# A change to a kernel

A Trainium2 kernel in raw Bass for eight cores. Each change is traced through the code before it is run; then its result is given, and at the end why.

## The inputs

From the reference program:

~~~python
D_MODEL = 1024
BATCH = 8
SEQ = 4096
DEPTH = 1
GRID_W = 64
CTX_LEN = 256
FOURIER_WIDTH = D_MODEL // 2
FOURIER_GROUPS = 4
FOURIER_GROUP_DIM = FOURIER_WIDTH // FOURIER_GROUPS
LRU_WIDTH = D_MODEL
LRU_HEADS = 8
LRU_HEAD_DIM = LRU_WIDTH // LRU_HEADS
LRU_CONV_W = 4
LRU_C = 8.0
N_DIR = 2
D_FF = 2816
N_MOD = 6
RMS_EPS = 1e-6
IN_WIDTH = FOURIER_WIDTH + 2 * LRU_WIDTH + 2 * D_MODEL
def setup_inputs(seed: int = 0) -> dict:
    key = jax.random.key(seed)
    ks = jax.random.split(key, 24)
    f32 = jnp.float32
    L, D, R, F = DEPTH, D_MODEL, LRU_WIDTH, FOURIER_WIDTH
    def nrm(k, shape, scale):
        return jax.random.normal(k, shape, f32) * scale
    a_target = jax.random.uniform(ks[12], (L, N_DIR, R), f32, 0.9, 0.999)
    sig = a_target ** (1.0 / LRU_C)
    lru_lambda = jnp.log(sig) - jnp.log1p(-sig)
    return {
        "x": nrm(ks[0], (BATCH, SEQ, D), 1.0),
        "c": nrm(ks[1], (BATCH, D), 1.0),
        "ctx": nrm(ks[2], (BATCH, CTX_LEN, D), 1.0),
        "c_ctx": nrm(ks[3], (D,), 1.0),
        "mod_w": nrm(ks[4], (L, D, N_MOD * D), 0.5 * D ** -0.5),
        "mod_b": nrm(ks[5], (L, N_MOD * D), 0.02),
        "norm1_g": 1.0 + nrm(ks[6], (L, D), 0.02),
        "norm2_g": 1.0 + nrm(ks[7], (L, D), 0.02),
        "w_in": nrm(ks[8], (L, D, IN_WIDTH), D ** -0.5),
        "lru_conv_w": nrm(ks[9], (L, LRU_CONV_W, R), LRU_CONV_W ** -0.5),
        "lru_conv_b": nrm(ks[10], (L, R), 0.02),
        "lru_ga_w": nrm(ks[11], (L, N_DIR, LRU_HEADS, LRU_HEAD_DIM, LRU_HEAD_DIM), LRU_HEAD_DIM ** -0.5),
        "lru_ga_b": nrm(ks[13], (L, N_DIR, R), 0.02),
        "lru_gx_w": nrm(ks[14], (L, N_DIR, LRU_HEADS, LRU_HEAD_DIM, LRU_HEAD_DIM), LRU_HEAD_DIM ** -0.5),
        "lru_gx_b": nrm(ks[15], (L, N_DIR, R), 0.02),
        "lru_lambda": lru_lambda,
        "w_fourier": nrm(ks[16], (L, F, D), F ** -0.5),
        "w_lru_out": nrm(ks[17], (L, R, D), R ** -0.5),
        "w_o": nrm(ks[18], (L, D, D), D ** -0.5),
        "ffn_w_up": nrm(ks[19], (L, D, 2 * D_FF), D ** -0.5),
        "ffn_conv_w": nrm(ks[20], (L, 3, 3, 2 * D_FF), 1.0 / 3.0),
        "ffn_conv_b": nrm(ks[21], (L, 2 * D_FF), 0.02),
        "ffn_w_down": nrm(ks[22], (L, D_FF, D), D_FF ** -0.5),
        "final_g": 1.0 + nrm(ks[23], (D,), 0.02),
    }
~~~

## The kernel

This version passes the check below. Parts that the changes do not touch are left out, as marked.

~~~python
import itertools
import numpy as np
import ml_dtypes
import concourse.bass as bass
import concourse.mybir as mybir
from concourse.bass_utils import run_bass_kernel_spmd
AF = mybir.ActivationFunctionType
ALU = mybir.AluOpType
F32 = mybir.dt.float32
BF16 = mybir.dt.bfloat16
SB_BASE = 16640
SB_END = 229344
NTOK = 4096
D = 1024
NCTX = 256
DFF = 2816
EPS = 1e-6
YSCALE = float(1.0 / np.sqrt(4096.0 * 128.0))
NB = 8
class Q:
    def __init__(self, e, passed):
        self.e = e
        self.passed = passed
    def wait_ge(self, sem, v):
        if v > 0 and self.passed.get(sem, 0) < v:
            self.passed[sem] = v
            self.e.wait_ge(SEM[sem], v)
SEM = {}
def build_program():
    nc = bass.Bass("TRN2", target_bir_lowering=False)
    def din(name, shape, dt=F32):
        return nc.dram_tensor(name, list(shape), dt, kind="ExternalInput").ap()
# ... lines 33 to 61 left out
    out_d = nc.dram_tensor("out", [NTOK, D], F32, kind="ExternalOutput").ap()
    win_s = nc.dram_tensor("win_s", [18, 128, 2048], BF16, kind="Internal").ap()
    wf_s = nc.dram_tensor("wf_s", [4, 128, 1024], BF16, kind="Internal").ap()
    wr_s = nc.dram_tensor("wr_s", [4, 128, 2048], BF16, kind="Internal").ap()
    wo_s = nc.dram_tensor("wo_s", [4, 128, 2048], BF16, kind="Internal").ap()
    wu_s = nc.dram_tensor("wu_s", [22, 128, 2048], BF16, kind="Internal").ap()
    wd_s = nc.dram_tensor("wd_s", [2, 128, 22, 512], BF16, kind="Internal").ap()
    x1_s = nc.dram_tensor("x1_s", [NTOK, D], F32, kind="Internal").ap()
    ps = [nc.alloc_psum_tensor(f"ps{i}", [128, 512], F32) for i in range(8)]
    class Alloc:
        def __init__(self, off):
            self.off = off
        def __call__(self, name, shape, dtype):
            n = 2 if dtype == BF16 else 4
            for d in shape[1:]:
                n *= d
            off, self.off = self.off, self.off + (n + 63) // 64 * 64
            assert self.off <= SB_END, (name, self.off)
            return nc.alloc_sbuf_tensor_at(name, list(shape), dtype, offset=off)
# ... lines 81 to 98 left out
    FBQ = sb("FBQ", [128, 44, 4], F32)
    I32 = sb("I32", [128, 32], BF16)
    small = sb("small", [128, 64], F32)
    SEL = sb("SEL", [2, 128], F32)
    EPS_AP = sb("EPS_AP", [128, 1], F32)
    QUARTER = sb("QUARTER", [128, 1], F32)
    G2ROW = sb("G2ROW", [128, D], F32)
    FGROW = sb("FGROW", [128, D], F32)
# ... lines 107 to 109 left out
    GA = sb("GA", [128, 2048], BF16)
    GX = sb("GX", [128, 2048], BF16)
    DYN = (sb.off + 63) // 64 * 64
    ZX_OFF = DYN
    Y_OFF = ZX_OFF + 65664
    ZF_OFF = Y_OFF + 32768
    T_OFF = ZF_OFF + 32768
    ZX = Alloc(ZX_OFF)("ZX", [128, 8, 4100], BF16)
    Y = Alloc(Y_OFF)("Y", [128, 4, 4096], BF16)
    ZF = Alloc(ZF_OFF)("ZF", [128, 32, 512], BF16)
# ... lines 120 to 134 left out
    for n in names:
        SEM[n] = nc.alloc_semaphore(name=n)
    passed = {k: {} for k in ("pe", "act", "dve", "pool", "sp")}
    def stage(pe=None, act=None, dve=None, pool=None, sp=None):
        with nc.Block() as block:
            if pe:
                @block.tensor
                def _(e):
                    pe(Q(e, passed["pe"]))
            if act:
                @block.scalar
                def _(e):
                    act(Q(e, passed["act"]))
            if dve:
                @block.vector
                def _(e):
                    dve(Q(e, passed["dve"]))
            if pool:
                @block.gpsimd
                def _(e):
                    pool(Q(e, passed["pool"]))
            if sp:
                @block.sync
                def _(e):
                    sp(Q(e, passed["sp"]))
    def act_norm_stats(q, i, xt, junk):
        e, sc = q.e, small[:, (2 * i) % 64:(2 * i) % 64 + 2]
        e.activation(out=junk[:], in_=xt, func=AF.Square, accum_out=sc[:, 0:1]).then_inc(SEM["n_sum"], 1)
        q.wait_ge("n_sum", i + 1)
        e.activation(out=sc[:, 1:2], in_=sc[:, 0:1], func=AF.Sqrt, bias=EPS_AP[:, 0:1], scale=1.0 / D).then_inc(SEM["n_rms"], 1)
    def dve_norm_scale(q, i, xt, xs):
        e, sc = q.e, small[:, (2 * i) % 64:(2 * i) % 64 + 2]
        q.wait_ge("n_rms", i + 1)
        e.reciprocal(out=sc[:, 1:2], in_=sc[:, 1:2]).then_inc(SEM["n_rcp"], 1)
        q.wait_ge("n_rcp", i + 1)
        q.wait_ge("n_tr", 2 * (i - 1))
        e.tensor_scalar(out=xs[i % 2][:], in0=xt, scalar1=sc[:, 1:2], scalar2=None, op0=ALU.mult).then_inc(SEM["n_xs"], 1)
    def pe_norm_transpose(q, i, xs, banks):
        e = q.e
        q.wait_ge("n_xs", i + 1)
        for half in range(2):
            q.wait_ge("n_eva" if half == 0 else "n_evd", i)
            for c in range(4):
                kc = half * 4 + c
                ins = e.transpose(ps[banks[half]][:, c * 128:(c + 1) * 128], xs[i % 2][:, kc * 128:(kc + 1) * 128], identf[:])
            ins.then_inc(SEM["n_tr"], 1)
    def act_norm_evict(q, i, scol, bcol, dst, bank):
        q.wait_ge("n_tr", 2 * i + 1)
        for kc in range(4):
            ins = q.e.activation(out=dst(kc), in_=ps[bank][:, kc * 128:(kc + 1) * 128], func=AF.Identity,
                                 bias=bcol[:, kc:kc + 1], scale=scol[:, kc:kc + 1])
        ins.then_inc(SEM["n_eva"], 1)
    def dve_norm_evict(q, i, scol, bcol, dst, bank):
        q.wait_ge("n_tr", 2 * i + 2)
        for kc in range(4, 8):
            ins = q.e.tensor_scalar(out=dst(kc), in0=ps[bank][:, (kc - 4) * 128:(kc - 3) * 128], scalar1=scol[:, kc:kc + 1],
                                    scalar2=bcol[:, kc:kc + 1], op0=ALU.mult, op1=ALU.add)
        ins.then_inc(SEM["n_evd"], 1)
    al = Alloc(ZX_OFF)
    MW = al("MW", [128, 8, 6144], BF16)
    MROW = Alloc(ZF_OFF)("MROW", [2, 6144], F32)
    al = Alloc(T_OFF)
    MBROW = al("MBROW", [2, 6144], F32)
    CV = al("CV", [128, 8, 2], F32)
    SCB = al("SCB", [128, 8, 2], BF16)
    FGT = al("FGT", [2, D], F32)
# ... lines 201 to 203 left out
    def sp_mod(q):
        e = q.e
        for dst, src in ((identf, idf_d), (identb, idb_d), (cc, cc_d), (n1g, n1g_d), (n2g, n2g_d), (lcw, lcw_d), (lcb, lcb_d),
                         (gab, gab_d), (gxb, gxb_d), (cneg, lam_d), (I32, i32_d), (FBQ, fbq_d)):
            e.dma_start(out=dst[:], in_=src).then_inc(SEM["consts"], 16)
        e.dma_start(out=CV[:], in_=cvec_d).then_inc(SEM["modin"], 16)
        e.dma_start(out=MBROW[:], in_=modb_d).then_inc(SEM["modin"], 16)
        q.wait_ge("sel", 3)
        e.dma_start(out=FGT[0:1, :], in_=fg_d).then_inc(SEM["fgt"], 16)
    def pool_mod(q):
        e = q.e
        for i in range(6):
            e.dma_start(out=MW[:, :, i * 1024:(i + 1) * 1024], in_=modw_v[:, :, i * 1024:(i + 1) * 1024]).then_inc(SEM[f"mw{i}"], 16)
        e.dma_start(out=GA[:], in_=ga_d).then_inc(SEM["gates"], 16)
        e.dma_start(out=GX[:], in_=gx_d).then_inc(SEM["gates"], 16)
        for m in range(18):
            e.dma_start(out=win_s[m].rearrange("p (kc c) -> p kc c", c=256), in_=win_v[m]).then_inc(SEM[f"cv_win{m // 4}"], 16)
    def act_mod(q):
        e = q.e
        q.wait_ge("modin", 32)
        e.activation(out=SCB[:], in_=CV[:], func=AF.Silu).then_inc(SEM["silu"], 1)
        for r, row in enumerate((G1ROW, G2ROW, FGROW)):
            for hc in range(2):
                q.wait_ge("rowmm", 2 * r + hc + 1)
                e.activation(out=row[:, hc * 512:(hc + 1) * 512], in_=ps[3 + hc][:], func=AF.Copy).then_inc(SEM["rowcp"], 1)
        q.wait_ge("consts", 192)
        e.activation(out=cneg[:], in_=cneg[:], func=AF.Exp, scale=-1.0).then_inc(SEM["lamt"], 1)
        q.wait_ge("lamt", 1)
        e.activation(out=cneg[:], in_=cneg[:], func=AF.Ln, bias=1.0).then_inc(SEM["lamt"], 1)
# ... lines 233 to 252 left out
    def dve_mod(q):
# ... lines 254 to 273 left out
        q.wait_ge("lamt", 2)
        e.tensor_scalar(out=cnegh[:], in0=cneg[:], scalar1=-4.0, scalar2=None, op0=ALU.mult).then_inc(SEM["lamt"], 1)
        q.wait_ge("lamt", 3)
        e.tensor_scalar(out=cneg[:], in0=cneg[:], scalar1=-8.0, scalar2=None, op0=ALU.mult)
# ... lines 278 to 280 left out
    XA = [Alloc(Y_OFF + i * 16384)(f"XA{i}", [128, 4, D], F32) for i in range(2)]
    al = Alloc(T_OFF)
    WA = al("WA", [128, 6, 8, 256], BF16)
    HL = [al(f"HL{i}", [128, 8, 512], BF16) for i in range(2)]
    JUNK = al("JUNK", [128, D], BF16)
    XS = [al(f"XS{i}", [128, D], F32) for i in range(2)]
    ZXC = Alloc(ZF_OFF)("ZXC", [128, 8, 260], BF16)
    al = Alloc(ZX_OFF)
# ... lines 289 to 294 left out
    def ctx_dst(j):
        return lambda kc: HL[0][:, kc, j * 128:(j + 1) * 128]
    def gate_slot(h):
        return h // 2, 4 + h // 2, slice((h % 2) * 256, (h % 2) * 256 + 256)
    def sp_ctx(q):
        e = q.e
        e.dma_start(out=XA[0][:, 0:2, :], in_=ctx_d.rearrange("(j p) d -> p j d", p=128)).then_inc(SEM["ctx"], 16)
        q.wait_ge("cv_win0", 64)
        q.wait_ge("cv_win1", 64)
        e.dma_start(out=WA[:].rearrange("p m kc c -> p m (kc c)"), in_=win_s[0:6].rearrange("m p f -> p m f")).then_inc(SEM["wa"], 16)
# ... lines 305 to 384 left out
    def pool_ctx(q):
        q.wait_ge("c_u", 32)
        q.e.tensor_copy(out=kUB[:], in_=kU[:]).then_inc(SEM["c_ub"], 1)
    stage(pe_ctx, act_ctx, dve_ctx, pool_ctx, sp_ctx)
    x_v = x_d.rearrange("(b j p) d -> b p j d", p=128, j=4)
    N_A = 2
    def a_dst(blk, j):
        return lambda kc: HL[blk % 2][:, kc, j * 128:(j + 1) * 128]
    def sp_a(q):
        for blk in range(NB):
            if blk >= 2:
                q.wait_ge("n_xs", N_A + 4 * (blk - 2) + 4)
            q.e.dma_start(out=XA[blk % 2][:], in_=x_v[blk]).then_inc(SEM[f"xa{blk % 2}"], 16)
    def pe_a_prep(q, blk, j):
        pe_norm_transpose(q, N_A + 4 * blk + j, XS, (0, 1))
# ... lines 400 to 482 left out
    def pool_a(q):
# ... lines 484 to 494 left out
        for hc in range(2):
            for m in range(11):
                e.dma_start(out=wd_s[hc][:, 2 * m:2 * m + 2, :], in_=wd_v[hc][:, 2 * m:2 * m + 2, :]).then_inc(SEM["cv_wd"], 16)
    stage(pe_a, act_a, dve_a, pool_a, sp_a)
    al = Alloc(T_OFF)
    CSB = [al(f"CSB{i}", [128, 16, 512], BF16) for i in range(3)]
    PQB = [al(f"PQB{i}", [128, 512], BF16) for i in range(2)]
    CS2 = al("CS2", [128, 32, 2], BF16)
    def sp_f(q):
        e = q.e
        e.dma_start(out=CS2[:], in_=cs2_d).then_inc(SEM["cst"], 16)
        for r in range(16):
            if r >= 3:
                q.wait_ge("f_mm", 4 * (r - 2))
            e.dma_start(out=CSB[r % 3][:], in_=cs_d[r // 2, r % 2]).then_inc(SEM[f"cs{r % 3}"], 16)
# ... lines 510 to 545 left out
        def mirror(ev):
            kb, g = ev // 4, ev % 4
            k0, s0 = kb * 256, 1 if kb == 0 else 0
            lo, hi = 4096 - k0 - 255, 4096 - k0 - s0
            q.wait_ge("f_cc", ev + 1)
            e.activation(out=Y[:, g, lo:hi + 1][:, ::-1], in_=ps[5 + 2 * (ev % 2)][:, s0:256], func=AF.Copy, scale=YSCALE).then_inc(SEM["f_ya"], 1)
# ... lines 552 to 565 left out
    def dve_f(q):
        e = q.e
        for ev in range(32):
            kb, g = ev // 4, ev % 4
            q.wait_ge("f_cc", ev + 1)
            e.tensor_scalar(out=Y[:, g, kb * 256:kb * 256 + 256], in0=ps[4 + 2 * (ev % 2)][:, 0:256], scalar1=YSCALE, scalar2=None, op0=ALU.mult).then_inc(SEM["f_yd"], 1)
        for g in range(4):
            ev = 32 + g
            q.wait_ge("f_cc", ev + 1)
            e.tensor_scalar(out=Y[:, g, 2048:2049], in0=ps[4 + 2 * (ev % 2)][:, 0:1], scalar1=YSCALE, scalar2=None, op0=ALU.mult).then_inc(SEM["f_yd"], 1)
    stage(pe_f, act_f, dve_f, None, sp_f)
    al = Alloc(ZF_OFF)
    LU = al("LU", [128, 4096], F32)
    LUB = al("LUB", [128, 4096], BF16)
    LH1 = al("LH1", [128, 4096], F32)
    LSET = [(al(f"LR{i}", [128, 1024], F32), al(f"LI{i}", [128, 1024], F32), al(f"LA{i}", [128, 1024], F32)) for i in range(3)]
    LHB = al("LHB", [128, 1024], F32)
    LCAR = al("LCAR", [128, 16], F32)
    LDG = al("LDG", [128, 2, 4, 128], BF16)
    TH, TW, NH = 1024, 512, 4
    def dirs(h):
        return (0, 1) if h % 2 == 0 else (1, 0)
    def quarters(d):
        return list(range(NH)) if d == 0 else list(range(NH - 1, -1, -1))
    def conv_order(h):
        return list(range(NH)) if h == 0 else quarters(dirs(h - 1)[1])
    def segs(h):
        return [(di, d, oi, hf) for di, d in enumerate(dirs(h)) for oi, hf in enumerate(quarters(d))]
    def conv_at(h, hf):
        return 4 * h + conv_order(h).index(hf)
    def pe_l_conv(q, h, pos):
        e, hf = q.e, conv_order(h)[pos]
        q.wait_ge("l_dg", h + 1)
        q.wait_ge("zxpad", 2)
        for s in range(2):
            ti = 2 * hf + s
            c = 8 * h + 2 * pos + s
            q.wait_ge("l_u", c - 3)
            for k in range(4):
                ins = e.matmul(ps[4 + c % 4][:], lhsT=LDG[:, h % 2, k, :], rhs=ZX[:, h, ti * TW + k:ti * TW + k + TW], start=k == 0, stop=k == 3)
            ins.then_inc(SEM["l_cmm"], 1)
    def act_l_conv(q, h, pos):
        e, hf = q.e, conv_order(h)[pos]
        if h > 0:
            q.wait_ge("l_bu", 8 * (h - 1) + 4 + pos + 1)
        for s in range(2):
            ti = 2 * hf + s
            c = 8 * h + 2 * pos + s
            q.wait_ge("l_cmm", c + 1)
            q.wait_ge("l_ub", 4 * (h - 1) + 4)
            e.activation(out=LU[:, ti * TW:(ti + 1) * TW], in_=ps[4 + c % 4][:], func=AF.Identity, bias=lcb[:, h:h + 1]).then_inc(SEM["l_u"], 1)
# ... lines 617 to 714 left out
        def diag(h):
            q.wait_ge("l_cmm", 8 * (h - 1))
            e.tensor_tensor(out=LDG[:, h % 2], in0=identb[:].unsqueeze(1).broadcast_to([128, 4, 128]),
                            in1=lcw[:, h, :].unsqueeze(2).broadcast_to([128, 4, 128]), op=ALU.mult).then_inc(SEM["l_dg"], 1)
        def cast(h, pos):
            hf = conv_order(h)[pos]
            q.wait_ge("l_u", 8 * h + 2 * pos + 2)
            if h > 0:
                q.wait_ge("l_gmm", 4 * (8 * (h - 1) + 4 + pos) + 4)
            e.tensor_copy(out=LUB[:, hf * TH:(hf + 1) * TH], in_=LU[:, hf * TH:(hf + 1) * TH]).then_inc(SEM["l_ub"], 1)
# ... lines 725 to 731 left out
    al = Alloc(ZF_OFF)
    XQ = [al(f"XQ{i}", [128, D], F32) for i in range(6)]
    HLB = [al(f"HLB{i}", [128, 8, 512], BF16) for i in range(2)]
    MG = al("MG", [128, 8, 512], BF16)
    GT = [al(f"GT{i}", [128, 512], F32) for i in range(2)]
    XSB = [al(f"XSB{i}", [128, D], F32) for i in range(2)]
    JUNKB = al("JUNKB", [128, D], BF16)
    NSB = min(8, (SB_END - al.off) // 4096)
    assert NSB >= 6, NSB
    RB = [al(f"rb{i}", [128, 2048], BF16) for i in range(NSB)]
    al = Alloc(ga_off)
    SG = [al(f"SG{i}", [128, 512], F32) for i in range(4)]
    N_B = N_A + 32
# ... lines 745 to 750 left out
    NPB = len(panels)
    b_src = {"win": win_s, "wf": wf_s, "wr": wr_s, "wo": wo_s}
    def xq_slot(kind, blk, j):
        order = j if (kind == "norm" and blk == 0) else (4 + 8 * (blk - 1) + j if kind == "norm" else 8 + 8 * blk + j)
        if kind == "res" and blk == 7:
            order = 4 + 8 * 7 + j
        return order
    def sp_b(q):
# ... lines 759 to 781 left out
        def store(blk, j):
            o = xq_slot("res", blk, j)
            q.wait_ge("b_x1", 8 * blk + 2 * j + 2)
            stores[o % 6] += 1
            for rp in range(2):
                for cp in range(2):
                    e.dma_start(out=x1_q[4 * blk + j, rp, cp], in_=XQ[o % 6][64 * rp + cp:64 * rp + 64:2, :]).then_inc(SEM[f"x1st{o % 6}"], 16)
        load(4)
        for blk in range(NB):
            for p in range(NPB):
# ... lines 792 to 806 left out
                n = 1024 if src == "wf" else 2048
                e.dma_start(out=RB[k % NSB][:, 0:n], in_=b_src[src][m]).then_inc(SEM[f"w{k % NSB}"], 16)
                if p == 11 and blk + 1 < NB:
                    load(4 + 8 * blk + 4)
# ... lines 811 to 819 left out
    def b_panel(q, blk, p):
        k = NPB * blk + p
        q.wait_ge(f"w{k % NSB}", 16 * (k // NSB + 1))
        return RB[k % NSB]
    def pe_b(q):
# ... lines 825 to 871 left out
    def b_dst(blk, j):
        return lambda kc: HLB[blk % 2][:, kc, j * 128:(j + 1) * 128]
    def act_b(q):
        e = q.e
        def stats(blk, j):
            o = xq_slot("norm", blk, j)
            q.wait_ge(f"xq{o % 6}", 16 * (o // 6 + 1))
            act_norm_stats(q, N_B + 4 * blk + j, XQ[o % 6][:], JUNKB)
        def finish(blk, j):
            act_norm_evict(q, N_B + 4 * blk + j, S1[:, 0, :], B1[:, 0, :], b_dst(blk, j), 0)
# ... lines 882 to 902 left out
    def dve_b(q):
        e = q.e
        def scale(blk, j):
            o = xq_slot("norm", blk, j)
            dve_norm_scale(q, N_B + 4 * blk + j, XQ[o % 6][:], XSB)
        def finish(blk, j):
            dve_norm_evict(q, N_B + 4 * blk + j, S1[:, 0, :], B1[:, 0, :], b_dst(blk, j), 1)
# ... lines 910 to 912 left out
        for blk in range(NB):
# ... lines 914 to 919 left out
            for m in range(8):
# ... lines 921 to 928 left out
                e.tensor_tensor(out=MG[:, m, :], in0=sa[:], in1=sr[:], op=ALU.add).then_inc(SEM["b_mg"], 1)
                if blk + 1 < NB:
                    if 2 <= m < 6:
                        scale(blk + 1, m - 2)
                    if 3 <= m < 7:
                        finish(blk + 1, m - 3)
            for j in range(4):
# ... lines 936 to 938 left out
                for hc in range(2):
# ... lines 940 to 945 left out
                    e.tensor_tensor(out=xr[:, hs], in0=xr[:, hs], in1=GT[hc][:], op=ALU.add).then_inc(SEM["b_x1"], 1)
    stage(pe_b, act_b, dve_b, None, sp_b)
    PL = 17 * 33
    RGP = 4
    al = Alloc(g_off)
    FCQ = al("FCQ", [128, 44, 64], BF16)
    H2 = al("H2", [128, 8, 2112], BF16)
    pb_off = al.off
    PB = al("PB", [128, 22, 2048], BF16)
    U = al("U", [128, 2, 4, PL], BF16)
    RG = [al(f"rgn{i}", [128, 2048], BF16) for i in range(RGP)]
    WUP = [t[:].rearrange("p (kc c) -> p kc c", c=256) for t in RG]
    WDP = [t[:].rearrange("p (kc c) -> p kc c", c=512) for t in RG]
    dn_off = al.off
    UT = [al(f"UT{i}", [128, 2, 4, PL], BF16) for i in range(2)]
    P = [al(f"P{i}", [128, 4, 512], BF16) for i in range(2)]
    GTG = [al(f"GTG{i}", [128, 512], F32) for i in range(2)]
    DG = [al(f"DG{i}", [128, 64, 32], BF16) for i in range(3)]
    dn_end = al.off
    al = Alloc(pb_off)
    XP = [al(f"XP{i}", [128, D], F32) for i in range(17)]
    JUNKP = al("JUNKP", [128, D], BF16)
    XSP = [al(f"XSP{i}", [128, D], F32) for i in range(2)]
    assert al.off <= dn_off - RGP * 4096
    al = Alloc(dn_off)
    XN = [al(f"XN{i}", [128, D], F32) for i in range(2)]
    XSN = [al(f"XSN{i}", [128, D], F32) for i in range(2)]
    XR = [al(f"XR{i}", [128, D], F32) for i in range(5)]
    JUNKN = al("JUNKN", [128, D], BF16)
    DT = [al(f"DT{i}", [128, 512], F32) for i in range(2)]
    SOUT = small
    NT = 17
    def x1_rows(half, n):
        if n < 16:
            q_, iq = n // 4, n % 4
            r0 = q_ * 1024 + (16 * half + 4 * iq) * 32
            return [(0, 128, r0)]
        rp, i = (0, 16) if half == 0 else (1, 15)
        return [(32 * cp, 32, (2 * rp + cp) * 1024 + i * 32) for cp in range(2)]
    def npart(n):
        return 128 if n < 16 else 64
    out_v = out_d.rearrange("(i rp j cp) d -> rp cp i j d", rp=2, j=32, cp=2)
    def h_buffers(half, n):
        if half == 0:
            return XP[n], XSP[n % 2], JUNKP
        return XN[n % 2], XSN[n % 2], JUNKN
    def h_loaded(q, half, n):
        if half == 0:
            q.wait_ge(f"xp{n // 4}", 64 if n < 16 else 32)
        else:
            q.wait_ge(f"xn{n % 2}", 16 * (n // 2) + 16 * len(x1_rows(half, n)))
    def h_stats(q, half, n):
        e, t, k = q.e, NT * half + n, npart(n)
        sc = small[0:k, (2 * t) % 32:(2 * t) % 32 + 2]
        x, _, junk = h_buffers(half, n)
        h_loaded(q, half, n)
        q.wait_ge("h_xs", t - 8)
        e.activation(out=junk[0:k, :], in_=x[0:k, :], func=AF.Square, accum_out=sc[:, 0:1]).then_inc(SEM["h_sum"], 1)
        q.wait_ge("h_sum", t + 1)
        e.activation(out=sc[:, 1:2], in_=sc[:, 0:1], func=AF.Sqrt, bias=EPS_AP[0:k, 0:1], scale=1.0 / D).then_inc(SEM["h_rms"], 1)
    def h_scale(q, half, n):
        e, t, k = q.e, NT * half + n, npart(n)
        sc = small[0:k, (2 * t) % 32:(2 * t) % 32 + 2]
        x, xs, _ = h_buffers(half, n)
        q.wait_ge("h_rms", t + 1)
        e.reciprocal(out=sc[:, 1:2], in_=sc[:, 1:2]).then_inc(SEM["h_rcp"], 1)
        q.wait_ge("h_rcp", t + 1)
        q.wait_ge("h_tr", 2 * (t - 1))
        e.tensor_scalar(out=xs[0:k, :], in0=x[0:k, :], scalar1=sc[:, 1:2], scalar2=None, op0=ALU.mult).then_inc(SEM["h_xs"], 1)
    def h_transpose(q, half, n, banks, after):
        e, t, k = q.e, NT * half + n, npart(n)
        xs = h_buffers(half, n)[1]
        q.wait_ge("h_xs", t + 1)
        for hv in range(2):
            q.wait_ge("h_eva" if hv == 0 else "h_evd", after + 1)
            for c in range(4):
                kc = hv * 4 + c
                ins = e.transpose(ps[banks[hv]][:, c * 128:c * 128 + k], xs[0:k, kc * 128:(kc + 1) * 128], identf[0:k, 0:k])
            ins.then_inc(SEM["h_tr"], 1)
    def h_evict_act(q, half, n, bank):
        t, k = NT * half + n, npart(n)
        q.wait_ge("h_tr", 2 * t + 1)
        for kc in range(4):
            ins = q.e.activation(out=H2[:, kc, n * 128:n * 128 + k], in_=ps[bank][:, kc * 128:kc * 128 + k], func=AF.Identity,
                                 bias=B2[:, kc:kc + 1], scale=S2[:, kc:kc + 1])
        ins.then_inc(SEM["h_eva"], 1)
    def h_evict_dve(q, half, n, bank):
        t, k = NT * half + n, npart(n)
        q.wait_ge("h_tr", 2 * t + 2)
        for kc in range(4, 8):
            ins = q.e.tensor_scalar(out=H2[:, kc, n * 128:n * 128 + k], in0=ps[bank][:, (kc - 4) * 128:(kc - 4) * 128 + k], scalar1=S2[:, kc:kc + 1],
                                    scalar2=B2[:, kc:kc + 1], op0=ALU.mult, op1=ALU.add)
        ins.then_inc(SEM["h_evd"], 1)
    def first_banks(n):
        return (4, 5) if n % 2 == 0 else (6, 7)
    def down_banks(u):
        return [4 * (u % 2) + j for j in range(4)]
    def norm_tiles(u):
        return [2 * u, 2 * u + 1] + ([16] if u == 7 else [])
    def u_use(s, k):
        return 9 * s + k
    def u_done(q, use):
        if use >= 0:
            if use % 2 == 0:
                q.wait_ge("u_act", use // 2 + 1)
            else:
                q.wait_ge("u_dve", (use + 1) // 2)
    def u_evict(q, s, k, copy):
        half = s // 22
        use = u_use(s, k)
        bank = ps[use % 4]
        q.wait_ge("u_mm", use + 1)
        q.wait_ge("u_dma", 256 * s)
        q.wait_ge("u_pad", 1 if half == 0 else 2)
# ... lines 1060 to 1070 left out
    def sp_g(q):
        e = q.e
        for n in range(NT):
            for p0, k, r0 in x1_rows(0, n):
                e.dma_start(out=XP[n][p0:p0 + k, :], in_=x1_s[r0:r0 + k, :]).then_inc(SEM[f"xp{n // 4}"], 16)
        ring = []
        def panel(src, freed):
            k = len(ring)
            if k >= RGP:
                q.wait_ge(*ring[k - RGP])
            ring.append(freed)
            return k
        def up_panel(half, cp, wi):
            m = wi * 11 + cp
            s = 22 * half + 2 * cp + 1
            k = panel(None, ("u_mm", u_use(s, 8) + 1))
            if half == 0:
                q.wait_ge("cv_wu", 352)
            e.dma_start(out=RG[k % RGP][:], in_=wu_s[m]).then_inc(SEM[f"w{k % RGP}"], 16)
        def down_panel(half, u, g):
            nc_ = min(4, 22 - 4 * g)
            k = panel(None, ("d_mm", 22 * (8 * half + u) + 4 * g + nc_))
            q.wait_ge("cv_wd", 352)
            e.dma_start(out=WDP[k % RGP][:, 0:nc_, :], in_=wd_s[u % 2][:, 4 * g:4 * g + nc_, :]).then_inc(SEM[f"w{k % RGP}"], 16)
        def turn_u(s):
            for k in range(9):
                u_done(q, u_use(s, k))
            q.wait_ge("v_mm", 8 * (s - 1))
            if s == 22:
                down_over(q)
            for g in range(4):
                for p in range(4):
                    e.dma_start(out=UT[s % 2][32 * p:32 * p + 32, :, g, :], in_=U[32 * g:32 * g + 32, :, p, :]).then_inc(SEM["u_dma"], 16)
        def turn_p(s):
            c = s % 22
            q.wait_ge("v_p", 4 * s + 4)
            if s == 0:
                q.wait_ge("h_eva", NT)
                q.wait_ge("h_evd", NT)
            if c == 0:
                q.wait_ge("d_mm", 176 * (s // 22))
            for g in range(4):
                for p in range(4):
                    e.dma_start(out=PB[32 * g:32 * g + 32, c, 512 * p:512 * p + 512], in_=P[s % 2][32 * p:32 * p + 32, g, :]).then_inc(SEM[f"p_dma{s % 2}"], 16)
        for half in range(2):
            for wi in range(2):
                up_panel(half, 0, wi)
            for c in range(22):
                s = 22 * half + c
                if c % 2 == 1 and c < 21:
                    for wi in range(2):
                        up_panel(half, c // 2 + 1, wi)
# ... lines 1123 to 1125 left out
            for g in range(4):
                down_panel(half, 0, g)
            turn_p(22 * half + 21)
            for u in range(8):
                for g in range(4 if u == 0 else 0, 6):
                    down_panel(half, u, g)
    w_used = [(NPB * NB - i + NSB - 1) // NSB for i in range(RGP)]
    def ring_wait(q, k):
        q.wait_ge(f"w{k % RGP}", 16 * (w_used[k % RGP] + k // RGP + 1))
    def up_ring(half, cp, wi):
        return (22 + 48) * half + 2 * cp + wi
    def down_ring(half, u, g):
        return (22 + 48) * half + 22 + 6 * u + g
    def pe_g(q):
        e = q.e
        def up(s):
            half, c = s // 22, s % 22
            for k in range(9):
                use = u_use(s, k)
                if use >= 4:
                    u_done(q, use - 4)
                if half == 1 and use < u_use(22, 4):
                    q.wait_ge("d_og", 4 * 7)
                if c == 0:
                    n = 2 * NT if half == 1 else (4 * (k % 4) + 4 if k < 8 else NT)
                    q.wait_ge("h_eva", n)
                    q.wait_ge("h_evd", n)
                for wi in ((k // 4,) if k < 8 else (0, 1)):
                    r = up_ring(half, c // 2, wi)
                    ring_wait(q, r)
                    w = WUP[r % RGP]
                    for kc in range(8):
                        if k < 8:
# ... lines 1159 to 1161 left out
                        ins = e.matmul(o, lhsT=w[:, kc, (c % 2) * 128:(c % 2) * 128 + 128], rhs=rhs, start=kc == 0, stop=kc == 7)
                ins.then_inc(SEM["u_mm"], 1)
        def conv(s):
            half = s // 22
            q.wait_ge("u_dma", 256 * (s + 1))
            if s == 22:
                q.wait_ge("d_og", 4 * 8)
            for g in range(4):
                for wi in range(2):
                    q.wait_ge("v_dg", 2 * s + wi + 1)
                    n = 4 * s + g - 2
                    q.wait_ge("v_gelu" if wi == 0 else "v_p", n + 1)
                    ut = UT[s % 2][:, wi, g, :].rearrange("p (i j) -> p i j", j=33)
                    for nb in range(4):
# ... lines 1176 to 1178 left out
                                       lhsT=DG[(2 * s + wi) % 3][:, m0:m0 + 4, :].rearrange("p o c -> p (o c)"),
                                       rhs=ut[:, a:a + 16, b:b + 32], start=nb == 0, stop=nb == 3)
                    ins.then_inc(SEM["v_mm"], 1)
        def down(half, u):
            tg = u // 2
            todo = norm_tiles(u) if half == 0 else []
            marks = {11 + 4 * i: n for i, n in enumerate(todo)}
            q.wait_ge("d_og", 4 * (8 * half + u - 1))
            if half == 0 and u > 0:
                q.wait_ge("h_eva", NT + norm_tiles(u - 1)[-1] + 1)
                q.wait_ge("h_evd", NT + norm_tiles(u - 1)[-1] + 1)
            if u == 0:
                for k in range(9):
                    u_done(q, u_use(22 * half + 21, k))
                q.wait_ge("p_dma0", 256 * 11 * (half + 1))
            for c in range(22):
                if u == 0 and c == 21:
                    q.wait_ge("p_dma1", 256 * 11 * (half + 1))
                elif u == 0 and c == 1:
                    q.wait_ge("p_dma1", 256 * (11 * (half + 1) - 1))
                r = down_ring(half, u, c // 4)
                ring_wait(q, r)
                for j in range(4):
                    t = 4 * tg + j
                    ins = e.matmul(ps[down_banks(u)[j]][:], lhsT=PB[:, c, t * 128:(t + 1) * 128], rhs=WDP[r % RGP][:, c % 4, :], start=c == 0, stop=c == 21)
                ins.then_inc(SEM["d_mm"], 1)
                if c in marks:
                    n = marks[c]
                    if u == 0:
                        q.wait_ge("v_gelu", 88)
                        q.wait_ge("v_p", 88)
                    else:
                        q.wait_ge("d_og", 4 * u)
                    h_transpose(q, 1, n, down_banks(u + 1)[0:2], NT + n - 1)
        for n in range(NT):
            h_transpose(q, 0, n, first_banks(n), n - 2)
        for half in range(2):
            for c in range(22):
                up(22 * half + c)
# ... lines 1218 to 1222 left out
    def out_tile(half, j):
        return 16 * half + j
    def down_over(q):
        q.wait_ge("o_out", 16)
        for i in range(5):
            q.wait_ge(f"os{i}", 64 * len([t for t in range(16) if t % 5 == i]))
    def act_g(q):
        e = q.e
        def copy(dst, src):
            return e.activation(out=dst, in_=src, func=AF.Copy)
        def ends(half, u):
            for j in range(4):
                t = out_tile(half, 4 * (u // 2) + j)
                sc = SOUT[:, 32 + (2 * t) % 32:32 + (2 * t) % 32 + 2]
                q.wait_ge("d_x1", 4 * (8 * half + u) + j + 1)
                q.wait_ge("o_out", t - 8)
                e.activation(out=JUNKN[:], in_=XR[t % 5][:], func=AF.Square, accum_out=sc[:, 0:1]).then_inc(SEM["o_sum"], 1)
                q.wait_ge("o_sum", t + 1)
                e.activation(out=sc[:, 1:2], in_=sc[:, 0:1], func=AF.Sqrt, bias=EPS_AP[:, 0:1], scale=1.0 / D).then_inc(SEM["o_rms"], 1)
        for n in range(NT):
            h_stats(q, 0, n)
            if n > 0:
                h_evict_act(q, 0, n - 1, first_banks(n - 1)[0])
        h_evict_act(q, 0, NT - 1, first_banks(NT - 1)[0])
        for half in range(2):
            for c in range(23):
                s = 22 * half + c
                if c < 22:
                    for k in range(9):
                        if u_use(s, k) % 2 == 0:
                            u_evict(q, s, k, copy).then_inc(SEM["u_act"], 1)
                if c > 0:
                    s -= 1
                    for g in range(4):
                        n = 4 * s + g
                        q.wait_ge("v_mm", 2 * n + 1)
                        q.wait_ge("v_p", n - 1)
                        if s == 22:
                            down_over(q)
                        e.activation(out=GTG[n % 2][:], in_=ps[4 + 2 * (g % 2)][:], func=AF.Gelu_apprx_tanh, bias=FBQ[:, s % 22, g:g + 1]).then_inc(SEM["v_gelu"], 1)
            if half == 0:
                q.wait_ge("v_mm", 8 * 22)
                for u in range(8):
                    for n in norm_tiles(u):
                        h_stats(q, 1, n)
                    for n in norm_tiles(u):
                        h_evict_act(q, 1, n, down_banks(u + 1)[0])
                    if u >= 2 and u % 2 == 0:
                        ends(half, u - 1)
                ends(half, 7)
            else:
                for u in range(1, 8, 2):
                    ends(half, u)
    def dve_g(q):
        e = q.e
        def copy(dst, src):
            return e.tensor_copy(out=dst, in_=src)
        def residual(half, u):
            hc = u % 2
            hs = slice(hc * 512, (hc + 1) * 512)
            for j in range(4):
                o = 4 * (8 * half + u) + j
                t = out_tile(half, 4 * (u // 2) + j)
                q.wait_ge("d_mm", 22 * (8 * half + u) + 22)
                q.wait_ge("d_x1", o - 1)
                e.tensor_tensor(out=DT[o % 2][:], in0=ps[down_banks(u)[j]][:], in1=G2ROW[:, hs], op=ALU.mult).then_inc(SEM["d_og"], 1)
                q.wait_ge("d_og", o + 1)
                q.wait_ge(f"xr{t % 5}", 16 * (t // 5 + 1))
                e.tensor_tensor(out=XR[t % 5][:, hs], in0=XR[t % 5][:, hs], in1=DT[o % 2][:], op=ALU.add).then_inc(SEM["d_x1"], 1)
        def ends(half, u):
            for j in range(4):
                t = out_tile(half, 4 * (u // 2) + j)
                rc = SOUT[:, 32 + (2 * t) % 32 + 1:32 + (2 * t) % 32 + 2]
                q.wait_ge("o_rms", t + 1)
                e.reciprocal(out=rc, in_=rc).then_inc(SEM["o_rcp"], 1)
                q.wait_ge("o_rcp", t + 1)
                e.scalar_tensor_tensor(out=XR[t % 5][:], in0=XR[t % 5][:], scalar=rc, in1=FGROW[:], op0=ALU.mult, op1=ALU.mult).then_inc(SEM["o_out"], 1)
        for n in range(NT):
            h_scale(q, 0, n)
            if n > 0:
                h_evict_dve(q, 0, n - 1, first_banks(n - 1)[1])
        h_evict_dve(q, 0, NT - 1, first_banks(NT - 1)[1])
        for half in range(2):
            for c in range(23):
                s = 22 * half + c
                if c < 22:
                    for k in range(9):
                        if u_use(s, k) % 2 == 1:
                            u_evict(q, s, k, copy).then_inc(SEM["u_dve"], 1)
                if c > 0:
                    s -= 1
                    for g in range(4):
                        n = 4 * s + g
                        q.wait_ge("v_mm", 2 * n + 2)
                        q.wait_ge("v_gelu", n + 1)
                        if s == 22:
                            down_over(q)
                        if s >= 2:
                            q.wait_ge(f"p_dma{s % 2}", 256 * (s // 2))
                        e.scalar_tensor_tensor(out=P[s % 2][:, g, :], in0=ps[5 + 2 * (g % 2)][:], scalar=FBQ[:, 22 + s % 22, g:g + 1], in1=GTG[n % 2][:],
                                               op0=ALU.add, op1=ALU.mult).then_inc(SEM["v_p"], 1)
            for u in range(8):
                if u > 0:
                    residual(half, u - 1)
                if half == 0:
                    for n in norm_tiles(u):
                        h_scale(q, 1, n)
                        h_evict_dve(q, 1, n, down_banks(u + 1)[1])
                if u >= 2 and u % 2 == 0:
                    ends(half, u - 1)
            residual(half, 7)
            ends(half, 7)
    def pool_g(q):
# ... lines 1336 to 1338 left out
        q.wait_ge("taps", 16)
        def diag(s, wi):
            d = 2 * s + wi
            q.wait_ge("v_mm", 8 * ((d - 3) // 2) + (7 if d % 2 == 1 else 8))
            e.tensor_tensor(out=DG[d % 3][:], in0=I32[:].unsqueeze(1).broadcast_to([128, 64, 32]),
                            in1=FCQ[:, 2 * (s % 22) + wi, :].unsqueeze(2).broadcast_to([128, 64, 32]), op=ALU.mult).then_inc(SEM["v_dg"], 1)
        def next_norm(n):
            if n >= 2:
                q.wait_ge("h_xs", NT + n - 1)
                q.wait_ge("h_sum", NT + n - 1)
            for p0, k, r0 in x1_rows(1, n):
                e.dma_start(out=XN[n % 2][p0:p0 + k, :], in_=x1_s[r0:r0 + k, :]).then_inc(SEM[f"xn{n % 2}"], 16)
        def residual_in(half, j):
            t = out_tile(half, j)
            if t >= 5:
                q.wait_ge(f"os{t % 5}", 64 * (t // 5))
            p0, k, r0 = x1_rows(half, j)[0]
            e.dma_start(out=XR[t % 5][:], in_=x1_s[r0:r0 + 128, :]).then_inc(SEM[f"xr{t % 5}"], 16)
        def result(half, j):
            t = out_tile(half, j)
            ch, iq = j // 4, j % 4
            q.wait_ge("o_out", t + 1)
            for i in range(4):
                e.dma_start(out=out_v[ch // 2, ch % 2, 16 * half + 4 * iq + i], in_=XR[t % 5][32 * i:32 * i + 32, :]).then_inc(SEM[f"os{t % 5}"], 16)
        for half in range(2):
# ... lines 1364 to 1370 left out
                    q.wait_ge("u_dma", 256 * 22)
                    e.memset(U[:, :, 2:4, 33 * 16:33 * 17], 0.0).then_inc(SEM["u_pad"], 1)
            q.wait_ge("v_mm", 8 * 22 * (half + 1))
            q.wait_ge("v_p", 4 * 22 * (half + 1))
            for sl in range(2):
                q.wait_ge(f"p_dma{sl}", 256 * 11 * (half + 1))
            if half == 0:
                next_norm(0)
                next_norm(1)
            for j in range(5):
                residual_in(half, j)
            for u in range(8):
                if half == 0 and u > 0:
                    for n in norm_tiles(u):
                        next_norm(n)
                if u >= 2 and u % 2 == 0:
                    for j in range(4):
                        result(half, 4 * (u // 2 - 1) + j)
                    for j in range(4):
                        if 4 * (u // 2) + 1 + j < 16:
                            residual_in(half, 4 * (u // 2) + 1 + j)
# ... lines 1392 to 1397 left out
_CONSTS = {}
def _consts():
# ... lines 1400 to 1403 left out
    k = np.arange(2048, dtype=np.int64)
    ang = 2.0 * np.pi * ((n[:, None] * k[None, :]) % 4096).astype(np.float64) / 4096.0
    C = np.cos(ang).astype(np.float32)
    S = np.sin(ang).astype(np.float32)
# ... lines 1408 to 1413 left out
    c = np.arange(128, dtype=np.int64)
    a2 = 2.0 * np.pi * ((c[:, None] * c[None, :]) % 128).astype(np.float64) / 128.0
    _CONSTS["cc"] = np.concatenate([np.cos(a2), -np.sin(a2), np.sin(a2)], axis=1).astype(np.float32).astype(bf)
    _CONSTS["identf"] = np.eye(128, dtype=np.float32)
    _CONSTS["identb"] = np.eye(128, dtype=np.float32).astype(bf)
    _CONSTS["i32"] = np.tile(np.eye(32, dtype=np.float32), (4, 1)).astype(bf)
    return _CONSTS
def _patch_taps(w):
    w = w.reshape(3, 3, 2, 22, 4, 32)
    t = np.zeros((2, 2, 32, 22, 2, 4, 2, 2, 2, 2), np.float32)
    for pr, pc, a, b, ro, co in itertools.product(range(2), repeat=6):
        dr, dc = 2 * a - 1 + pr - ro, 2 * b - 1 + pc - co
        if abs(dr) <= 1 and abs(dc) <= 1:
            t[pr, pc, :, :, :, :, a, b, ro, co] = w[dr + 1, dc + 1].transpose(3, 1, 0, 2)
    return np.ascontiguousarray(t.reshape(128, 44, 64))
def make_in_maps(x, c, ctx, c_ctx, mod_w, mod_b, norm1_g, norm2_g, w_in, lru_conv_w, lru_conv_b,
# ... lines 1430 to 1432 left out
    K = _consts()
    col8 = lambda v: f(np.asarray(v).reshape(8, 128).T)
    p28 = lambda v: f(np.asarray(v).reshape(2, 8, 128).transpose(2, 0, 1))
    shared = {
        "mod_w": f(mod_w[0]),
        "mod_b2": f(np.tile(np.asarray(mod_b[0]).reshape(1, -1), (2, 1))),
# ... lines 1439 to 1449 left out
        "fbq": f(np.tile(np.asarray(ffn_conv_b[0]).reshape(44, 4, 32).transpose(2, 0, 1), (4, 1, 1))),
# ... lines 1451 to 1466 left out
_NC = {}
def kernel(**inputs):
    if "nc" not in _NC:
        _NC["nc"] = build_program()
    in_maps = make_in_maps(**inputs)
    res = run_bass_kernel_spmd(_NC["nc"], in_maps, core_ids=list(range(8)))
    out = np.stack([np.asarray(r["out"]) for r in res.results], axis=0)
    return out.astype(np.float32)
~~~

## The check

Each version is built for the chip and then run in the instruction-level simulator with its race detector on. The run must end, and the outputs must be finite and agree with the reference within bounds. A version can fail by a data race, a semaphore race, a deadlock, NaN or inf, wrong values, a read of memory that it has not written, or a refusal by the build. The simulator fills memory that was never written with NaN and refuses most reads of bytes that still belong to an earlier tile. The race detector takes semaphore waits and drains, with what follows from them, as order. Queue order serves between TensorE's matmuls and transposes, except in the row-tile case below; on another engine it does not order a compute instruction's write after an earlier compute instruction's read, whatever the distance. It also counts as data races, when nothing orders them, two engines on one PSUM bank and 32-partition quadrant, reads included; two matmuls from different row tiles of one tiling mode into one bank and quadrant; and two Pool instructions in which different Q7 cores both read or both write the same 16 partitions, the cores being counted from each operand's start partition. A wait on an engine's compute instruction covers its earlier compute instructions. Most reads of SBUF or PSUM bytes last written under another tensor's name are refused, padding included.

## Change 1, to the kernel above

~~~diff
--- before.py
+++ after.py
@@ -949,6 +949,7 @@
     RGP = 4
     al = Alloc(g_off)
     FCQ = al("FCQ", [128, 44, 64], BF16)
+    H2_OFF = al.off
     H2 = al("H2", [128, 8, 2112], BF16)
     pb_off = al.off
     PB = al("PB", [128, 22, 2048], BF16)
@@ -956,6 +957,8 @@
     RG = [al(f"rgn{i}", [128, 2048], BF16) for i in range(RGP)]
     WUP = [t[:].rearrange("p (kc c) -> p kc c", c=256) for t in RG]
     WDP = [t[:].rearrange("p (kc c) -> p kc c", c=512) for t in RG]
+    al2 = Alloc(H2_OFF)
+    WDH = [al2(f"wdh{i}", [128, 4, 512], BF16) for i in range(4)]
     dn_off = al.off
     UT = [al(f"UT{i}", [128, 2, 4, PL], BF16) for i in range(2)]
     P = [al(f"P{i}", [128, 4, 512], BF16) for i in range(2)]
@@ -1041,7 +1044,9 @@
     def down_banks(u):
         return [4 * (u % 2) + j for j in range(4)]
     def norm_tiles(u):
-        return [2 * u, 2 * u + 1] + ([16] if u == 7 else [])
+        if u == 0:
+            return []
+        return list(range(3 * u - 3, 3 * u)) if u < 4 else [2 * u + 1, 2 * u + 2]
     def u_use(s, k):
         return 9 * s + k
     def u_done(q, use):
@@ -1089,9 +1094,21 @@
             e.dma_start(out=RG[k % RGP][:], in_=wu_s[m]).then_inc(SEM[f"w{k % RGP}"], 16)
         def down_panel(half, u, g):
             nc_ = min(4, 22 - 4 * g)
-            k = panel(None, ("d_mm", 22 * (8 * half + u) + 4 * g + nc_))
-            q.wait_ge("cv_wd", 352)
-            e.dma_start(out=WDP[k % RGP][:, 0:nc_, :], in_=wd_s[u % 2][:, 4 * g:4 * g + nc_, :]).then_inc(SEM[f"w{k % RGP}"], 16)
+            if half == 0:
+                k = panel(None, ("d_mm", 22 * u + 4 * g + nc_))
+                q.wait_ge("cv_wd", 352)
+                e.dma_start(out=WDP[k % RGP][:, 0:nc_, :], in_=wd_s[u % 2][:, 4 * g:4 * g + nc_, :]).then_inc(SEM[f"w{k % RGP}"], 16)
+                return
+            i = 6 * u + g
+            if i < 4:
+                q.wait_ge(*ring[up_ring(1, 10, 0) - 2 + i])
+            elif i < 8:
+                q.wait_ge("u_mm", u_use(43, 8) + 1)
+            else:
+                pu, pg = (i - 8) // 6, (i - 8) % 6
+                q.wait_ge("d_mm", 22 * (8 + pu) + 4 * pg + min(4, 22 - 4 * pg))
+            buf, sem, _ = last_panel(i)
+            e.dma_start(out=buf[:, 0:nc_, :], in_=wd_s[u % 2][:, 4 * g:4 * g + nc_, :]).then_inc(SEM[sem], 16)
         def turn_u(s):
             for k in range(9):
                 u_done(q, u_use(s, k))
@@ -1129,7 +1146,12 @@
             for u in range(8):
                 for g in range(4 if u == 0 else 0, 6):
                     down_panel(half, u, g)
-    w_used = [(NPB * NB - i + NSB - 1) // NSB for i in range(RGP)]
+    w_used = [(NPB * NB - i + NSB - 1) // NSB if i < NSB else 0 for i in range(8)]
+    def last_panel(i):
+        k = up_ring(1, 11, 0) + i % 8
+        if i % 8 < 4:
+            return WDP[k % RGP], f"w{k % RGP}", 16 * (w_used[k % RGP] + k // RGP + 1 + i // 8)
+        return WDH[i % 8 - 4], f"w{i % 8}", 16 * (w_used[i % 8] + i // 8 + 1)
     def ring_wait(q, k):
         q.wait_ge(f"w{k % RGP}", 16 * (w_used[k % RGP] + k // RGP + 1))
     def up_ring(half, cp, wi):
@@ -1182,9 +1204,9 @@
         def down(half, u):
             tg = u // 2
             todo = norm_tiles(u) if half == 0 else []
-            marks = {11 + 4 * i: n for i, n in enumerate(todo)}
+            marks = {7 + 6 * i: n for i, n in enumerate(todo)}
             q.wait_ge("d_og", 4 * (8 * half + u - 1))
-            if half == 0 and u > 0:
+            if half == 0 and u > 1:
                 q.wait_ge("h_eva", NT + norm_tiles(u - 1)[-1] + 1)
                 q.wait_ge("h_evd", NT + norm_tiles(u - 1)[-1] + 1)
             if u == 0:
@@ -1196,19 +1218,20 @@
                     q.wait_ge("p_dma1", 256 * 11 * (half + 1))
                 elif u == 0 and c == 1:
                     q.wait_ge("p_dma1", 256 * (11 * (half + 1) - 1))
-                r = down_ring(half, u, c // 4)
-                ring_wait(q, r)
+                if half == 0:
+                    r = down_ring(half, u, c // 4)
+                    ring_wait(q, r)
+                    wd = WDP[r % RGP]
+                else:
+                    wd, sem, full = last_panel(6 * u + c // 4)
+                    q.wait_ge(sem, full)
                 for j in range(4):
                     t = 4 * tg + j
-                    ins = e.matmul(ps[down_banks(u)[j]][:], lhsT=PB[:, c, t * 128:(t + 1) * 128], rhs=WDP[r % RGP][:, c % 4, :], start=c == 0, stop=c == 21)
+                    ins = e.matmul(ps[down_banks(u)[j]][:], lhsT=PB[:, c, t * 128:(t + 1) * 128], rhs=wd[:, c % 4, :], start=c == 0, stop=c == 21)
                 ins.then_inc(SEM["d_mm"], 1)
                 if c in marks:
                     n = marks[c]
-                    if u == 0:
-                        q.wait_ge("v_gelu", 88)
-                        q.wait_ge("v_p", 88)
-                    else:
-                        q.wait_ge("d_og", 4 * u)
+                    q.wait_ge("d_og", 4 * u)
                     h_transpose(q, 1, n, down_banks(u + 1)[0:2], NT + n - 1)
         for n in range(NT):
             h_transpose(q, 0, n, first_banks(n), n - 2)
@@ -1239,6 +1262,9 @@
                 e.activation(out=JUNKN[:], in_=XR[t % 5][:], func=AF.Square, accum_out=sc[:, 0:1]).then_inc(SEM["o_sum"], 1)
                 q.wait_ge("o_sum", t + 1)
                 e.activation(out=sc[:, 1:2], in_=sc[:, 0:1], func=AF.Sqrt, bias=EPS_AP[:, 0:1], scale=1.0 / D).then_inc(SEM["o_rms"], 1)
+        def next_norm(n):
+            for p0, k, r0 in x1_rows(1, n):
+                e.dma_start(out=XN[n % 2][p0:p0 + k, :], in_=x1_s[r0:r0 + k, :]).then_inc(SEM[f"xn{n % 2}"], 16)
         for n in range(NT):
             h_stats(q, 0, n)
             if n > 0:
@@ -1262,11 +1288,15 @@
                         e.activation(out=GTG[n % 2][:], in_=ps[4 + 2 * (g % 2)][:], func=AF.Gelu_apprx_tanh, bias=FBQ[:, s % 22, g:g + 1]).then_inc(SEM["v_gelu"], 1)
             if half == 0:
                 q.wait_ge("v_mm", 8 * 22)
+                next_norm(0)
+                next_norm(1)
                 for u in range(8):
                     for n in norm_tiles(u):
                         h_stats(q, 1, n)
-                    for n in norm_tiles(u):
                         h_evict_act(q, 1, n, down_banks(u + 1)[0])
+                        if n + 2 < NT:
+                            q.wait_ge("h_xs", NT + n + 1)
+                            next_norm(n + 2)
                     if u >= 2 and u % 2 == 0:
                         ends(half, u - 1)
                 ends(half, 7)
@@ -1342,12 +1372,6 @@
             q.wait_ge("v_mm", 8 * ((d - 3) // 2) + (7 if d % 2 == 1 else 8))
             e.tensor_tensor(out=DG[d % 3][:], in0=I32[:].unsqueeze(1).broadcast_to([128, 64, 32]),
                             in1=FCQ[:, 2 * (s % 22) + wi, :].unsqueeze(2).broadcast_to([128, 64, 32]), op=ALU.mult).then_inc(SEM["v_dg"], 1)
-        def next_norm(n):
-            if n >= 2:
-                q.wait_ge("h_xs", NT + n - 1)
-                q.wait_ge("h_sum", NT + n - 1)
-            for p0, k, r0 in x1_rows(1, n):
-                e.dma_start(out=XN[n % 2][p0:p0 + k, :], in_=x1_s[r0:r0 + k, :]).then_inc(SEM[f"xn{n % 2}"], 16)
         def residual_in(half, j):
             t = out_tile(half, j)
             if t >= 5:
@@ -1374,15 +1398,9 @@
             q.wait_ge("v_p", 4 * 22 * (half + 1))
             for sl in range(2):
                 q.wait_ge(f"p_dma{sl}", 256 * 11 * (half + 1))
-            if half == 0:
-                next_norm(0)
-                next_norm(1)
             for j in range(5):
                 residual_in(half, j)
             for u in range(8):
-                if half == 0 and u > 0:
-                    for n in norm_tiles(u):
-                        next_norm(n)
                 if u >= 2 and u % 2 == 0:
                     for j in range(4):
                         result(half, 4 * (u // 2 - 1) + j)
~~~

### Trace

1. The hunks in order.
   - `H2_OFF`, then `WDH`: four [128, 4, 512] BF16 tiles laid over the start of `H2`.
   - `norm_tiles`: u=0 gives none, u=1..3 give three each, u=4..7 give two each.
   - `down_panel`: half 1 leaves `ring` for eight buffers, with new waits and semaphores.
   - `w_used` grows to eight entries; `last_panel` is new.
   - `down`: marks at c=7, 13, 19; the u>1 guard; the `v_gelu`/`v_p` waits at u=0 dropped; rhs chosen by half.
   - `next_norm` moves from Pool to ACT; ACT evicts per tile.

2. Space of `WDH`. Each tile is 4·512·2 = 4096 bytes, four make 16384. `H2` is 8·2112·2 = 33792 bytes. `al2` is separate, so `dn_off` does not move.

3. Do the first `WDH` writes meet reads of `H2`? Panels i=4..7 wait `u_mm` ≥ `u_use(43, 8) + 1` = 396, the last up matmul, so `H2` has had its last read. Its evictions precede those matmuls through `h_eva`/`h_evd` ≥ 34. Nothing uses `H2` afterwards. The rows read under the `wdh` name are c%4 within the panel; for g=5, `nc_`=2 and c=20, 21 read rows 0 and 1. Only written rows are read.

4. Panel counts in half 1. `ring` holds 22+48+22 = 92 entries. `up_ring(1,10,0)` = 90, so i=0..3 wait on `ring[88..91]`, the entries four before k=92..95. Slots are 0..3, each with 23 earlier uses. `last_panel` asks for `w_used + 23 + 1 + i // 8`, which matches. At i=8, `pu, pg` = (0, 0) and the wait is `d_mm` ≥ 180, the consumption of panel 0. At i=13, (0, 5): 22·8+20+2 = 198, panel 5. At i=47, i−8 = 39 gives (6, 3): 22·14+12+4 = 324. Panel i−8 is the one that used that buffer.

5. Do two in-flight DMAs share a `w` semaphore? Refill i waits for the matmuls of i−8, which waited for that DMA's full count. The Trainium skill's DMA page warns against shared counts in flight; here each slot has one. For `w4`..`w7`, `w_used` counts the phase-B uses k ≡ i mod `NSB`, zero if i ≥ `NSB`. The names list is among the left-out lines, so whether it has all eight cannot be read; `NSB` may reach eight and the list is built before `NSB` is computed. The dropped `cv_wd` wait was already met on this queue in half 0.

6. The dropped waits at u=0. `down(0,1)` writes banks 4..7, which ACT (4, 6) and DVE (5, 7) read during the conv tail. Its `d_og` wait is 4·(1−1) = 0, and the `h_eva` guard skips u=1. Does anything order those reads before it? In `down(0,0)` at c=21, PE waits `p_dma1` ≥ 256·11 = 2816. The last 256 come from `turn_p(21)`, issued by SP after `v_p` ≥ 88, and each `v_p` instruction waited `v_gelu` ≥ n+1. So both readers are finished before `down(0,1)`. Half 1 has no marks and rests on the same chain. Closed by `q.wait_ge("p_dma1", 256 * 11 * (half + 1))`.

7. Transpose banks. u=1 puts tiles 0, 1, 2 in banks 0, 1 after `d_og` ≥ 4, residual(0) having read them. u=2 puts 3, 4, 5 in banks 4, 5 after `d_og` ≥ 8. u=7 puts 15, 16 in banks 0, 1 after `d_og` ≥ 28. `down(2)` rewrites banks 0..3 after `h_eva` and `h_evd` ≥ 17+2+1 = 20, tile 2's evictions. After u=7, `up(22)` waits for 34 of each. ACT and DVE take the bank from the same u. The lists cover 0..16 once: 9 + 8 = 17.

8. Can this stick? At u=1 ACT does stats(0), then waits in evict(0) for PE's c=7 transpose. PE needs `d_og` ≥ 4 and `h_xs` ≥ 18. DVE does residual(0), whose `d_mm` ≥ 22 is complete and whose `XR` load Pool starts after conv, then scale(0). PE transposes; ACT and DVE evict; stats(1) follows, and PE's c=13 transpose waits for it. DVE's scale(1) needs `h_tr` ≥ 2·(18−1) = 34, long met. At u=2 tiles precede `ends(half, 1)` on both engines. At u=7, tile 16 follows 15 likewise. No cycle appears.

9. `XN` loads on ACT. `next_norm(n + 2)` follows `h_xs` ≥ 17+n+1: DVE has read `XN[n % 2]` for tile n, and through `h_rms` and `h_sum` ACT's Square has read it too. `xn0` before tile 16 has 8·16 = 128, and two DMAs bring 160, the full value `h_loaded` asks for. Loading stops at n+2=16. DMA from ACT is legal; the skill's DMA page has SP and Activation as the HWDGE pair.

10. First loads, with fewer gates. Pool used to wait for `v_mm`, `v_p` and both `p_dma`; ACT waits only `v_mm` ≥ 176. Are the `XN` bytes free? `UT0` is 2·4·561·2 = 8976, padded to 9024. `XN0` and `XN1` take 0..8192 from `dn_off`, all in `UT0`. Its readers are conv matmuls and its writers are DMAs conv waited on, so `v_mm` covers both. `P` starts at 18048, outside. `XSN` takes 8192..16384, in `UT0`/`UT1`; DVE itself waited `v_mm` 176 for n=87. `JUNKN` at 36864..38912 lies in `DG1`/`DG2`, also read only by conv and written by Pool before `v_dg`.

11. Later reuse. `turn_u(22)` writes `UT0` after `down_over` with `o_out` ≥ 16, which comes after every half-0 `h_xs` on DVE. The removed Pool waits on `h_xs`/`h_sum` served only the moved loads; `result` keeps `o_out`. The x1 rows are stored in phase B; its closing lines are left out, but `sp_g` reads `x1_s` with no wait of its own.

12. No fault was found in the printed lines. The riskiest access is the `down(0,1)` write of banks 4..7 without the old waits, closed by the `p_dma1` wait at c=21; next is `WDH` over `H2`, closed by the `u_mm` 396 wait. The remaining risk sits in unseen names and stage ends. The forecast is that the version passes.

Verdict before the run: it passes the check (chance of passing: 87 in 100).

### Result

The version passed the check. It also gave the right result on a Trainium2 chip.

## Why change 1 passed

A near version deadlocked:

~~~text
DeadlockException: Deadlock detected!
simulate(): machine quiescent with 5 timeline(s) still parked — deadlock:
  Core 0: SP waits for PE, PE waits for SP.
  Core 0: SP is stuck at I-27355 (EventSemaphore, just before kernel.py:1111): d_mm (Sem248) is 198 and must be >= 202. PE I-20931 (Matmult, kernel.py:1230) would add 1, but comes 4 instructions after I-20927, where PE is stuck; 153 more instructions would add to it.
[cut]
~~~

From that version to this one:

~~~diff
--- before.py
+++ after.py
@@ -1147,5 +1147,5 @@
                 for g in range(4 if u == 0 else 0, 6):
                     down_panel(half, u, g)
-    w_used = [(NPB * NB - i + NSB - 1) // NSB for i in range(8)]
+    w_used = [(NPB * NB - i + NSB - 1) // NSB if i < NSB else 0 for i in range(8)]
     def last_panel(i):
         k = up_ring(1, 11, 0) + i % 8
~~~

The easiest place to break is the semaphore target of the four new `WDH` buffers. Their waits ask for `16 * (w_used[i % 8] + i // 8 + 1)`, so `w_used` must equal the number of DMAs that phase B really put on `w4` to `w7`. Phase B signals `w{k % NSB}`, so an index at or above `NSB` gets none. The line that keeps this right is `w_used = [(NPB * NB - i + NSB - 1) // NSB if i < NSB else 0 for i in range(8)]`.

The near version lacks `if i < NSB else 0`. For such an index it gives a positive count, and PE waits for increments that nobody makes.

Its message fits. `d_mm` stands at 198, which is 22·8 + 22: `down(1, 0)` has finished. SP is parked for 202 = 22·9 + 4, the wait before panel 14, which needs panel 6. PE is parked four instructions before the matmul that would add one, and the message has it waiting for SP, so it stands at panel 6's semaphore at `down(1, 1)`, c = 0. Panel 6 is `w6`. The two versions differ only for indices at or above `NSB`, so a hang on `w6` means that `NSB` is at most 6; `assert NSB >= 6` makes it 6, and panels 4 and 5 had passed accordingly.

The trace in hindsight. The forecast was right. Step 5 decided it: "zero if i ≥ `NSB`" states the guard that the near version lacks, though the trace did not rank it as the riskiest place or say that a positive count would hang PE. Step 6's chain through `p_dma1` ≥ 2816 and step 3's `u_mm` 396 recount correctly. The pass settles step 5's doubt whether all eight semaphore names exist, and, for the simulator, step 11's doubt about the order of the `x1_s` stores; both rest on left-out lines.

To carry over. When a change gives new buffers semaphores that an earlier phase also counts on, recount per index how many increments that phase makes, including indices beyond its ring size, where the count is zero.
